# A change to a kernel

A Trainium2 kernel in raw Bass. Each change is traced through the code before it is run; then its result is given, and at the end why.

## The inputs

From the reference program:

~~~python
D_MODEL = 1024
BATCH = 1
SEQ = 256
DEPTH = 2
CHUNK = 64
N_MIXERS = 2
N_POOL_LAYERS = (DEPTH + 1) // 2
N_ATTN_LAYERS = DEPTH // 2
RMS_EPS = 1e-6
POOL_WINDOWS = (2, 4, 8, 16)
POOL_GROUPS = len(POOL_WINDOWS)
POOL_GW = D_MODEL // POOL_GROUPS
N_HEADS = 8
HEAD_DIM = 64
D_ATTN = N_HEADS * 2 * HEAD_DIM
Q_BLOCK = 128
ATTN_SCALE = HEAD_DIM ** -0.5
SUBLN_EPS = 1e-5
NEG_INF = -1e30
N_GROUPS = 4
EXPERTS_PER_GROUP = 8
N_EXPERTS = N_GROUPS * EXPERTS_PER_GROUP
TOP_K = 2
D_EXPERT = 512
DISPATCH_BLOCK = 256
kernel_name = "hybrid_pool_diffattn_hiermoe"
_drawn_inputs = setup_inputs
def setup_inputs(seed: int = 0) -> dict:
    key = jax.random.key(seed)
    ks = jax.random.split(key, 24)
    f32 = jnp.float32
    D = D_MODEL
    def nrm(k, shape, scale):
        return jax.random.normal(k, shape, f32) * scale
    return {
        "x": nrm(ks[0], (BATCH, SEQ, D), 1.0),
        "norm_mix_g": 1.0 + nrm(ks[1], (DEPTH, D), 0.02),
        "norm_ffn_g": 1.0 + nrm(ks[2], (DEPTH, D), 0.02),
        "pool_w": nrm(ks[3], (N_POOL_LAYERS, POOL_GROUPS, POOL_GW, POOL_GW), POOL_GW ** -0.5),
        "pool_scale": 1.0 + nrm(ks[4], (N_POOL_LAYERS, D), 0.02),
        "attn_wq": nrm(ks[5], (N_ATTN_LAYERS, D, D_ATTN), D ** -0.5),
        "attn_wk": nrm(ks[6], (N_ATTN_LAYERS, D, D_ATTN), D ** -0.5),
        "attn_wv": nrm(ks[7], (N_ATTN_LAYERS, D, D_ATTN), D ** -0.5),
        "attn_wo": nrm(ks[8], (N_ATTN_LAYERS, D_ATTN, D), D_ATTN ** -0.5),
        "attn_lq1": nrm(ks[9], (N_ATTN_LAYERS, HEAD_DIM), 0.1),
        "attn_lk1": nrm(ks[10], (N_ATTN_LAYERS, HEAD_DIM), 0.1),
        "attn_lq2": nrm(ks[11], (N_ATTN_LAYERS, HEAD_DIM), 0.1),
        "attn_lk2": nrm(ks[12], (N_ATTN_LAYERS, HEAD_DIM), 0.1),
        "attn_subln_g": 1.0 + nrm(ks[13], (N_ATTN_LAYERS, 2 * HEAD_DIM), 0.02),
        "moe_wg": nrm(ks[14], (DEPTH, D, N_GROUPS), D ** -0.5),
        "moe_bg": nrm(ks[15], (DEPTH, N_GROUPS), 0.01),
        "moe_we": nrm(ks[16], (DEPTH, D, N_EXPERTS), D ** -0.5),
        "moe_be": nrm(ks[17], (DEPTH, N_EXPERTS), 0.01),
        "moe_w1": nrm(ks[18], (DEPTH, N_EXPERTS, D, D_EXPERT), D ** -0.5),
        "moe_w3": nrm(ks[19], (DEPTH, N_EXPERTS, D, D_EXPERT), D ** -0.5),
        "moe_w2": nrm(ks[20], (DEPTH, N_EXPERTS, D_EXPERT, D), D_EXPERT ** -0.5),
        "final_g": 1.0 + nrm(ks[21], (D,), 0.02),
    }
def setup_inputs(seed=0):
    import zlib
    import numpy as np
    out = dict(_drawn_inputs(seed))
    spreads = {}
    factors = {'attn_lq1': 5.111,
     'attn_lk1': 8.0,
     'attn_subln_g': 10.373,
     'moe_bg': 9.282,
     'moe_be': 3.298,
     'final_g': 7.547,
     'attn_lq2': 8.0,
     'attn_lk2': 8.0}
    for name, (base, spread) in spreads.items():
        noise = np.random.default_rng([zlib.crc32(name.encode()), seed]).standard_normal(out[name].shape)
        drawn = base * np.exp(spread * noise) if base else spread * noise
        out[name] = __import__('jax').numpy.asarray(drawn.astype(out[name].dtype))
    for name, factor in factors.items():
        out[name] = (out[name] * factor).astype(out[name].dtype)
    return out
~~~

## The kernel

This version passes the check below. Parts that the changes do not touch are left out, as marked.

~~~python
import math
from contextlib import ExitStack
import numpy as np
import concourse.bass as bass
from concourse import mybir
F32 = mybir.dt.float32
I32 = mybir.dt.int32
ALU = mybir.AluOpType
ACT = mybir.ActivationFunctionType
AX = mybir.AxisListType.X
P = 128
S, D = 256, 1024
TH = S // P
KT = D // P
NH, HD = 8, 64
NG, EPG = 4, 8
NE = NG * EPG
F = 512
JT = F // P
SB = 32
NB = 2
CAP = SB * NB
PASSES = S // CAP
E4 = P // SB
GPB = 2
BODY = GPB * E4
ITERS = NE // BODY
KPR = KT // E4
NGRP = NE // E4
ACC = 4
# ... lines 31 to 37 left out
PEN = 1e30
LAM_INIT = 0.8 - 0.6 * math.exp(-0.3)
LW = P + S
NR = NG + NE
assert GPB % 2 == 0 and NGRP % 2 == 0
assert (CPE * NE) % RING == 0 and ACH % RING == 0 and (CPE * BODY) % RING == 0
C_ID, C_U, C_ONE, C_DIST = 0, P, 2 * P, 3 * P
C_IOTA = C_DIST + LW
C_PLACE = C_IOTA + CAP
C_GROUP = C_PLACE + NE
# ... lines 48 to 54 stand in the diff
    c[:, C_ID:C_ID + P] = np.eye(P)
    c[:, C_U:C_U + P] = i[:, None] < i[None, :]
    c[:, C_ONE:C_ONE + P] = 1.0
    for half, at, keys in ((0, 0, P), (1, P, S)):
        q, k = i[:, None] + half * P, np.arange(keys)[None, :]
# ... lines 60 to 63 left out
    for g, win in enumerate(WINDOWS):
        t = np.arange(S)
# ... lines 66 to 71 left out
def build(nc, x, norm_mix_g, norm_ffn_g, pool_w, pool_scale, wq, wk, wv, wo, lq1, lk1, lq2, lk2, subln_g,
          moe_wg, moe_bg, moe_we, moe_be, moe_w1, moe_w3, moe_w2, final_g, consts, out):
    with ExitStack() as ctx:
# ... lines 75 to 79 left out
        x_sb = sb("x_sb", [P, TH, D])
        h_sb = sb("h_sb", [P, TH, D])
        hT = sb("hT", [P, KT, S])
# ... lines 83 to 86 left out
        work = sb("work", [P, 6144])
        work2 = sb("work2", [P, 2304])
# ... lines 89 to 93 left out
        W = sb("W", [P, TH, NE])
        A = sb("A", [P, TH, NE])
        small = sb("small", [P, 1088])
        cnt = sb("cnt", [P, NE + NGRP + 1], I32)
        ident, upper, ones = (cst[:, c:c + P] for c in (C_ID, C_U, C_ONE))
# ... lines 99 to 104 left out
        ssq, mean_x, root_x, newt_x = (small[:, c:c + 2] for c in (0, 2, 4, 6))
# ... lines 106 to 108 left out
        we_raw = work[:, 5632:6144].rearrange("p (l n) -> p l n", l=2)
        wg_raw = work2[:, 0:64].rearrange("p (l n) -> p l n", l=2)
        band = work[:, 0:len(WINDOWS) * BW]
        pw = work[:, 1536:1536 + 2048].rearrange("p (g c d) -> p g c d", g=4, c=2)
        mixT = work[:, 3584:3584 + 2048].rearrange("p (m s) -> p m s", m=KT)
        diag = work[:, 0:S].rearrange("p (t q) -> p t q", t=TH)
        qk = work[:, 0:4096].rearrange("p (m h s) -> p m h s", m=2, h=NH)
        qT = work[:, 0:2048].rearrange("p (h s) -> p h s", h=NH)
        kT = work[:, 2048:4096].rearrange("p (h s) -> p h s", h=NH)
        v_sb = work[:, 4096:6144].rearrange("p (t n) -> p t n", t=TH)
        prob = work2[:, 0:4 * LW].rearrange("p (b c w) -> p b c w", b=2, c=2)
        aT = work2[:, 4 * LW:6 * LW].rearrange("p (b w) -> p b w", b=2)
        xg = work[:, 0:4096].rearrange("p (u k b e s) -> p u k b e s", u=2, k=KT, b=NB, e=E4)
# ... lines 122 to 138 stand in the diff
        s_x = [sem("s_x0"), sem("s_x1")]
        s_c, s_band, s_pw, s_wraw, s_rb, s_lam = (sem(n) for n in ("s_c", "s_band", "s_pw", "s_wraw", "s_rb", "s_lam"))
        s_rows = sem("s_rows")
# ... lines 142 to 148 left out
        s_x2 = sem("s_x2")
# ... lines 150 to 162 left out
        s_vs = [sem("s_vs_v"), sem("s_vs_a")]
        s_q, s_qc = sem("s_q"), sem("s_qc")
        s_k = sem("s_k")
        s_S, s_L, s_ex, s_p = sem("s_S"), sem("s_L"), sem("s_ex"), sem("s_p")
        s_m = sem("s_m")
        s_aT, s_aTc, s_o = sem("s_aT"), sem("s_aTc"), sem("s_o")
        s_osq, s_oroot, s_os = sem("s_osq"), sem("s_oroot"), sem("s_os")
        s_oT, s_oTc, s_wo = sem("s_oT"), sem("s_oTc"), sem("s_wo")
        s_ls, s_le = sem("s_ls"), sem("s_le")
        STEPS = ("onehot", "gated", "xg", "xgc", "gu", "exp", "den", "sig", "gh", "act", "actT", "y", "yc_v", "yc_a",
                 "gt", "gtc", "sc", "shift", "passed", "wl0", "wl1", "wl2")
        def moe_sems(name):
            return {k: sem(f"{name}_{k}") for k in STEPS}
        s_xg1 = [sem("xg1_0"), sem("xg1_1")]
# ... lines 177 to 182 stand in the diff
            if j < 2:
                return (moe_w1, moe_w3)[j][layer, e, :, :].rearrange("(p k) n -> p (k n)", k=KT)
            return moe_w2[layer, e, :, :].rearrange("(p j) n -> p (j n)", j=JT)
# ... lines 186 to 192 left out
        def hT_gain(number):
            return gcol[:, (1, 0, 2)[number], :]
        block = ctx.enter_context(nc.Block())
        @block.sync
        def _(sp):
# ... lines 198 to 206 left out
            for t in range(TH):
                sp.dma_start(x_sb[:, t, :], x[0, t * P:(t + 1) * P, :]).then_inc(s_x[t], 16)
# ... lines 209 to 220 left out
            for layer in range(2):
# ... lines 222 to 226 left out
                def stream(it, c):
                    e, j = divmod(c - RING, CPE)
                    sp.wait_ge(used[j], it * BODY + (layer * NE + e + 1))
# ... lines 230 to 235 left out
                fb = more[layer]
                sp.wait_ge(s_route, layer + 1)
                most = sp.value_load(cnt[0:1, NE + NGRP:NE + NGRP + 1], min_val=0, max_val=S)
                with sp.If(most > CAP):
                    sp.wait_ge(main["y"], NE * (layer + 1))
                    with sp.Fori(0, PASSES - 1) as m:
                        with sp.If(most > CAP * m + CAP):
                            with sp.Fori(0, NE) as e:
# ... lines 244 to 246 left out
                                sp.wait_ge(fb["y"], n + 1)
                                sp.sem_inc(fb["passed"], 1)
# ... lines 249 to 258 left out
        def _(pool):
            def row(dst, src):
                return pool.dma_start(dst, src.to_broadcast([P] + list(src.shape[1:])))
# ... lines 262 to 268 left out
            pool.wait_ge(s_x2, 4)
            row(gain[:, :], final_g.rearrange("(a d) -> a d", a=1)).then_inc(gain_in, 16)
        @block.tensor
        def _(pe):
# ... lines 273 to 279 stand in the diff
            def keep_clock(products, bank):
                for _ in range(products):
                    pe.matmul(ps[:, bank, :], zero, cst[:, 0:512], start=True, stop=True)
            def broadcast(r, bank):
                p = slice(32 * r, 32 * r + 1)
                for i in range(2):
                    mm = pe.matmul(ps[:, bank + i, :], ones_row[p, :], rows[p, 512 * i:512 * (i + 1)], start=True, stop=True)
                mm.then_inc(s_bc, 1)
            def wait_hT(number, t):
                for s in s_hT:
                    pe.wait_ge(s, 2 * number + t + 1)
            def route(layer, number):
# ... lines 292 to 296 left out
                for t in range(TH):
                    if t > 0 and layer == 1:
                        transposes(number, t)
                    wait_hT(number, t)
                    for k in range(KT):
                        mm = pe.matmul(ps[:, 5, t * 64:t * 64 + NR], hT[:, k, t * P:(t + 1) * P],
                                       wr[:, layer, k, :], start=(k == 0), stop=(k == KT - 1))
                mm.then_inc(s_lg, 1)
# ... lines 305 to 315 left out
            def gather(signal, u, r, bank=4, cols=slice(0, NB * P)):
                for q in range(KPR):
                    kt = KPR * r + q
                    for t in range(TH):
                        mm = pe.matmul(xg_ps(bank)[:, q, cols], h_sb[:, t, kt * P:(kt + 1) * P],
                                       onehot[:, u, t].rearrange("p b e s -> p (b e s)")[:, cols],
                                       start=(t == 0), stop=(t == TH - 1))
                mm.then_inc(signal, 1)
            def first_gather(s, placed):
                pe.wait_ge(s["onehot"], placed)
                for r in range(E4):
                    gather(s["xg"], 0, r, FIRST[r])
            def first_blocks(layer):
                pe.wait_ge(main["onehot"], layer * (NGRP + 1) + 1)
                for r in range(E4):
                    if r == E4 - 1:
                        pe.wait_ge(s_route, layer + 1)
                    gather(main["xg"], 0, r, FIRST[r], slice(0, P))
                most = pe.value_load(cnt[0:1, NE:NE + 1], min_val=0, max_val=S)
                with pe.If(most > SB):
                    pe.wait_ge(main["xgc"], (layer * (NGRP + 1) + 1) * E4)
# ... lines 337 to 343 stand in the diff
                    else:
                        with pe.If(count > SB):
                            step()
                def expert(k):
                    n1 = g * E4 + k + 1
                    count = tokens(k)
                    lo, hi = sorted((chunk(k, 0), chunk(k, 1)))
                    w = ring[:, lo:hi + 1:hi - lo, :].rearrange("p m (k n) -> p m k n", k=KT)
                    def gate_up(b, kts):
                        for kt in kts:
                            if k == 0 and b == 0 and kt % KPR == 0:
                                pe.wait_ge(s["xgc"], rounds + (kt // KPR + 1 - E4))
                            for j in range(JT):
                                mm = pe.matmul(gu_ps[SB * j:SB * (j + 1), b, :, :], xg[:, u, kt, b, k, :],
                                               w[:, :, kt, P * j:P * (j + 1)], start=(kt == 0 and b == 0),
                                               stop=(kt == KT - 1), skip_group_check=True)
                        return mm
                    gate_up(0, range(0, 4))
                    second_block(count, lambda: gate_up(1, range(0, 4)))
                    gate_up(0, range(4, 7))
                    second_block(count, lambda: gate_up(1, range(4, 8)))
                    gate_up(0, range(7, 8)).then_inc(s["gu"], 1)
                    if k == 0:
# ... lines 367 to 389 stand in the diff
                            for i in range(4):
                                mm = pe.matmul(y_ps[SB * i:SB * (i + 1), b, :], actT[:, b, SB * j:SB * (j + 1)],
                                               w[:, j, 256 * i:256 * (i + 1)], start=(j == 0 and b == 0),
                                               stop=(j == JT - 1), skip_group_check=True)
                        return mm
# ... lines 395 to 422 stand in the diff
                first_blocks(layer)
# ... lines 424 to 431 stand in the diff
                            c = CPE * (gg * E4 + k) + j
# ... lines 433 to 439 stand in the diff
                    with pe.If(most > CAP * m + CAP):
                        first_gather(fb, m * (NGRP + 1) + 1)
                        with pe.Fori(0, NGRP // 2) as pair:
                            for u in range(2):
                                g = m * NGRP + pair * 2 + u
                                def chunk(k, j, g=g):
# ... lines 446 to 452 stand in the diff
            broadcast(1, 6)
            pe.wait_ge(s_h, 2)
            pe.wait_ge(s_band, 16)
            for m in range(KT):
                at = (m // 2) * BW
                o = ps[:, m // 2, (m % 2) * S:(m % 2 + 1) * S]
                pe.matmul(o, h_sb[:, 0, m * P:(m + 1) * P], band[:, at:at + S], start=True, stop=False)
                mm = pe.matmul(o[:, P:S], h_sb[:, 1, m * P:(m + 1) * P], band[:, at + S:at + BW], start=False, stop=True)
                if m % 2 == 1:
                    mm.then_inc(s_mix, 1)
            pe.wait_ge(s_pw, 16)
            for t in range(TH):
                if t == 1:
                    pe.wait_ge(s_bcc, 1)
                for g in range(4):
                    if t == 0:
                        pe.wait_ge(s_mixT[g % 2], g // 2 + 1)
                    for c in range(2):
                        mm = pe.matmul(ps[:, 4 + 2 * t + g // 2, (g % 2) * S:(g % 2 + 1) * S],
                                       mixT[:, 2 * g + c, t * P:(t + 1) * P], pw[:, g, c, :],
                                       start=(c == 0), stop=(c == 1))
                mm.then_inc(s_po, 1)
# ... lines 475 to 477 left out
            def second_layer():
                transposes(1, 0)
                u = CPE * NE // RING + 1
                def matrix(c, kt):
                    return ring[:, c + kt // 4, :].rearrange("p (k n) -> p k n", k=4)[:, kt % 4, :]
                for t in range(TH):
                    wait_hT(1, t)
                    for kt in range(KT):
                        if t == 0 and kt % 4 == 0:
                            pe.wait_ge(loaded[kt // 4], 16 * u)
# ... lines 488 to 494 stand in the diff
                for t in range(TH):
# ... lines 496 to 504 stand in the diff
                            if h == 0 and kt % 4 == 0:
                                pe.wait_ge(loaded[2 + 2 * i + kt // 4], 16 * u)
                            mm = pe.matmul(ps[:, h % 2, i * S:(i + 1) * S], matrix(2 + 2 * i, kt)[:, h * P:(h + 1) * P],
                                           hT[:, kt, :], start=(kt == 0), stop=(kt == KT - 1))
                    mm.then_inc(s_q, 1)
                def scores(h):
                    pe.wait_ge(s_qc, h + 1)
                    if h == 0:
                        for s in s_vs:
# ... lines 514 to 516 left out
                    for queries, keys in ((slice(0, P), slice(0, P)), (slice(P, S), slice(0, S))):
                        for c in range(2):
                            r = slice(HD * c, HD * (c + 1))
                            cols = slice(queries.start, queries.start + keys.stop)
                            mm = pe.matmul(ps[:, 2 + c, cols], qT[r, h, queries], kT[r, h, keys], start=True, stop=True)
                    mm.then_inc(s_S, 1)
                def turn_weights(h):
# ... lines 524 to 529 left out
                    pe.transpose(bank[:, 2 * P:3 * P], qT[:, h, P:S], ident).then_inc(s_aT, 1)
# ... lines 531 to 539 left out
                def turn_output(h):
                    pe.wait_ge(s_os, h + 1)
                    for t in range(TH):
                        mm = pe.transpose(ps[:, 5 + h % 2, S + t * P:S + (t + 1) * P], h_sb[:, t, h * P:(h + 1) * P], ident)
                    mm.then_inc(s_oT, 1)
                def project(t, heads):
                    for h in heads:
# ... lines 547 to 549 left out
                        for i in range(2):
                            mm = pe.matmul(ps[:, 2 * t + i, :], qT[:, h, t * P:(t + 1) * P],
                                           matrix(6, h)[:, 512 * i:512 * (i + 1)], start=(h == 0), stop=(h == NH - 1))
                            if h == NH - 1:
                                mm.then_inc(s_wo, 1)
# ... lines 555 to 583 left out
                most = pe.value_load(cnt[0:1, NE + NGRP:NE + NGRP + 1], min_val=0, max_val=S)
                with pe.If(most > CAP):
                    passes(1, most)
            most = pe.value_load(cnt[0:1, NE + NGRP:NE + NGRP + 1], min_val=0, max_val=S)
# ... lines 588 to 593 left out
        def _(act_e):
            chain = [0]
            def norm(count, t, squares=None):
                squares = h_sb[:, t, :] if squares is None else squares
                if count == 0:
                    act_e.wait_ge(s_x[t], 16)
                else:
                    act_e.wait_ge(s_x2, 2 * (count - 1) + t + 1)
                one = slice(t, t + 1)
                act_e.activation(squares, x_sb[:, t, :], ACT.Square, accum_out=ssq[:, one]).then_inc(s_ssq, 1)
                act_e.wait_ge(s_ssq, 2 * count + t + 1)
                chain[0] += 1
                act_e.activation(root_x[:, one], ssq[:, one], ACT.Ln, scale=1.0 / D, bias=eps_x).then_inc(s_a, 1)
                act_e.wait_ge(s_a, chain[0])
                act_e.activation(root_x[:, one], root_x[:, one], ACT.Exp, scale=-0.5).then_inc(s_root, 1)
# ... lines 609 to 615 stand in the diff
                    kt = KPR * r + q
                    ins = act_e.mul(xg[:, u, kt].rearrange("p b e s -> p (b e s)")[:, cols], xg_ps(bank)[:, q, cols],
                                    gcol[:, 1 + layer, kt:kt + 1])
                return ins
            def gathered(s, layer, u, r, number, bank=4):
                act_e.wait_ge(s["xg"], number)
                with_gain(layer, u, r, bank, slice(0, NB * P)).then_inc(s["xgc"], 1)
            def first_gathered(s, layer, rounds):
                for r in range(E4):
                    gathered(s, layer, 0, r, rounds + r + 1, FIRST[r])
            def first_blocks_gathered(layer):
                for r in range(E4):
                    act_e.wait_ge(main["xg"], layer * (NGRP + 1) * E4 + r + 1)
                    with_gain(layer, 0, r, FIRST[r], slice(0, P)).then_inc(main["xgc"], 1)
                act_e.wait_ge(s_route, layer + 1)
                most = act_e.value_load(cnt[0:1, NE:NE + 1], min_val=0, max_val=S)
                with act_e.If(most > SB):
                    for r in range(E4):
                        act_e.wait_ge(s_xg1[layer], r + 1)
                        with_gain(layer, 0, r, FIRST[r], slice(P, 2 * P)).then_inc(s_xg1c[layer], 1)
            def group(s, layer, g, u, rounds, gates):
                for k in range(E4):
                    n1 = g * E4 + (k + 1)
# ... lines 639 to 652 stand in the diff
                    for gg in range(GPB):
                        group(main, layer, it * GPB + (layer * NGRP + gg), gg % 2,
                              it * (GPB * E4) + (layer * (NGRP + 1) + gg + 1) * E4,
                              lambda k, gg=gg: int(swapped(gg * E4 + k)))
                fb = more[layer]
                most = act_e.value_load(cnt[0:1, NE + NGRP:NE + NGRP + 1], min_val=0, max_val=S)
                with act_e.If(most > CAP):
                    with act_e.Fori(0, PASSES - 1) as m:
                        with act_e.If(most > CAP * m + CAP):
                            first_gathered(fb, layer, m * ((NGRP + 1) * E4))
                            with act_e.Fori(0, NGRP // 2) as pair:
                                for u in range(2):
                                    group(fb, layer, m * NGRP + pair * 2 + u, u, (m * (NGRP + 1) + pair * 2 + (u + 1)) * E4, lambda k: 0)
# ... lines 666 to 674 left out
            def copy_gain(number, dst, bank):
                act_e.wait_ge(s_bc, number)
                act_e.copy(dst, ps[:, bank:bank + 2, :].rearrange("p a b -> p (a b)")).then_inc(s_bcc, 1)
# ... lines 678 to 682 left out
            def normalise_tokens(layer, t):
                act_e.wait_ge(s_r, 4 * layer + t + 1)
                act_e.mul(h_sb[:, t, :].rearrange("p (k q) -> p k q", k=KT),
                          x_sb[:, t, :].rearrange("p (q k) -> p k q", k=KT), root_x[:, t:t + 1]).then_inc(s_hn, 1)
            act_e.wait_ge(gcol_in, 48)
            for t in range(TH):
                copy_hT(0, t)
                norm(1, t, work[:, 0:D])
# ... lines 691 to 696 left out
                norm(2, t)
            act_e.wait_ge(s_ls, 1)
            act_e.activation(small[:, 434:436], small[:, 432:434], ACT.Exp).then_inc(s_le, 1)
# ... lines 700 to 706 stand in the diff
            def output_root(h):
                act_e.wait_ge(s_o, h + 1)
                if h >= 1:
# ... lines 710 to 726 left out
            def copy_output(h):
                act_e.wait_ge(s_oT, h + 1)
                act_e.copy(qT[:, h, :], ps[:, 5 + h % 2, S:2 * S]).then_inc(s_oTc, 1)
# ... lines 730 to 747 left out
        def _(ve):
            chain = [0]
            def then(ins):
                chain[0] += 1
                ins.then_inc(s_v, 1)
                ve.wait_ge(s_v, chain[0])
            def newton(root, mean, factor):
                if root.shape[1] == 1:
                    then(ve.scalar_tensor_tensor(factor, root, mean, root, ALU.mult, ALU.mult))
                else:
                    then(ve.tensor_tensor(factor, root, root, ALU.mult))
                    then(ve.tensor_tensor(factor, factor, mean, ALU.mult))
                then(ve.scalar_tensor_tensor(root, factor, 1.5, root, ALU.add, ALU.mult))
            def root(count, t):
                one = slice(t, t + 1)
                ve.wait_ge(s_ssq, 2 * count + t + 1)
                then(ve.tensor_scalar(mean_x[:, one], ssq[:, one], -0.5 / D, -0.5 * RMS_EPS, ALU.mult, ALU.add))
                ve.wait_ge(s_root, 2 * count + t + 1)
                newton(root_x[:, one], mean_x[:, one], newt_x[:, one])
            def norm(count, t, g):
                root(count, t)
# ... lines 769 to 775 stand in the diff
                ve.sem_inc(s_r, 1)
            def sm(at, *shape):
                n = int(np.prod(shape))
                v = small[:, at:at + n]
                return v if len(shape) == 1 else v.rearrange("p (a b) -> p a b", a=shape[0])
            def wide(v, n):
                return v.unsqueeze(2).to_broadcast([P, v.shape[1], n])
            def numbers(n):
                return places[:, 0:n].unsqueeze(1).to_broadcast([P, TH, n])
            def first_max(vals, n, top, hit, index):
                then(ve.tensor_reduce(top, vals, AX, ALU.max))
                for t in range(TH):
                    ins = ve.scalar_tensor_tensor(hit[:, t, :], vals[:, t, :], top[:, t:t + 1], places[:, 0:n],
                                                  ALU.is_ge, ALU.mult)
                then(ins)
                then(ve.tensor_reduce(index, hit, AX, ALU.min))
            def route(layer):
                L = sm(192, TH, NR)
                hit = sm(264, TH, NE)
                M = sm(328, TH, NE)
# ... lines 796 to 803 left out
                for t in range(TH):
                    ins = ve.scalar_tensor_tensor(L[:, t, :], ps[:, 5, t * 64:t * 64 + NR], root_x[:, t:t + 1],
# ... lines 806 to 808 left out
                for t in range(TH):
                    ins = ve.tensor_scalar(M[:, t, :], group_of, gidx[:, t:t + 1], -PEN, ALU.not_equal, ALU.mult)
# ... lines 811 to 817 left out
                for t in range(TH):
                    ins = ve.scalar_tensor_tensor(A[:, t, :], places, idx2[:, t:t + 1], one1[:, t, :], ALU.is_equal, ALU.add)
                ins.then_inc(s_A, 1)
# ... lines 821 to 826 left out
                counts, most = sm(640, NE), sm(640 + NE, NGRP)
# ... lines 828 to 832 left out
            def gates(layer):
                eg, e2 = sm(400, TH, NG), sm(416, TH)
                gs, den, w1, w2 = sm(486, TH), sm(490, TH), sm(492, TH), sm(494, TH)
# ... lines 836 to 846 left out
            def place(s, gl, u):
                for t in range(TH):
                    ins = ve.tensor_tensor(onehot[:, u, t, :, :, :],
# ... lines 850 to 852 left out
                ins.then_inc(s["onehot"], 1)
            def gate_rows(s, n1, blocks, m):
                b = slice(0, blocks)
                ve.wait_ge(s["exp"], n1)
                ve.tensor_scalar(sg[:, 1, b, :], sg[:, 0, b, :], 1.0, None, ALU.add).then_inc(s["den"], 1)
                ve.wait_ge(s["den"], n1)
                ve.reciprocal(sg[:, 2, b, :], sg[:, 1, b, :]).then_inc(s["sig"], 1)
                ve.wait_ge(s["sig"], n1)
                ve.tensor_tensor(sg[:, 3, b, :], sg[:, 2, b, :], gu_ps[:, b, m, :], ALU.mult).then_inc(s["gh"], 1)
                ve.wait_ge(s["gh"], n1)
                ve.tensor_tensor(act[:, b, :], sg[:, 3, b, :], gu_ps[:, b, 1 - m, :], ALU.mult).then_inc(s["act"], 1)
                ve.wait_ge(s["act"], n1)
                for i in range(blocks):
                    ins = ve.transpose(actT[:, i, :].rearrange("p (q s) -> p q s", q=JT),
                                       act[:, i, :].rearrange("p (i q) -> p q i", q=JT))
                ins.then_inc(s["actT"], 1)
            def group(s, g, gl, u, placed, tokens, gates):
                ve.wait_ge(s["xg"], placed * E4)
                place(s, gl + 1, 1 - u)
                ve.wait_ge(s["onehot"], placed)
                for t in range(TH):
                    ins = ve.tensor_tensor(gated[:, t, :, :, :], onehot[:, u, t, :, :, :],
                                           W[:, t, bass.ds(gl * E4, E4)].unsqueeze(1).unsqueeze(3).to_broadcast([P, NB, E4, SB]),
                                           ALU.mult)
                ins.then_inc(s["gated"], 1)
                for k in range(E4):
                    n1 = g * E4 + (k + 1)
                    count = tokens(k)
                    if count is None:
                        gate_rows(s, n1, NB, gates(k))
                    else:
                        with ve.If(count > SB):
                            gate_rows(s, n1, NB, gates(k))
# ... lines 886 to 895 stand in the diff
                    for gg in range(GPB):
                        def tokens(k, gg=gg):
                            return ve.value_load(cnt[0:1, bass.ds(it * BODY + (gg * E4 + k), 1)], min_val=0, max_val=S)
                        group(main, it * GPB + (layer * NGRP + gg), it * GPB + gg, gg % 2,
                              it * GPB + (layer * (NGRP + 1) + gg + 1), tokens,
                              lambda k, gg=gg: int(swapped(gg * E4 + k)))
                fb = more[layer]
                most = ve.value_load(cnt[0:1, NE + NGRP:NE + NGRP + 1], min_val=0, max_val=S)
                with ve.If(most > CAP):
                    with ve.Fori(0, PASSES - 1) as m:
                        with ve.If(most > CAP * m + CAP):
                            ve.tensor_scalar(R[:, :, 0:NE], R[:, :, 0:NE], -float(CAP), None, ALU.add).then_inc(fb["shift"], 1)
                            ve.wait_ge(fb["shift"], m + 1)
                            place(fb, 0, 0)
                            with ve.Fori(0, NGRP // 2) as pair:
# ... lines 911 to 923 stand in the diff
            then(ve.memset(R[:, :, NE:NE + E4], 0.0))
            ve.memset(zero, 0.0).then_inc(s_z, 1)
            ve.wait_ge(s_bc, 1)
            for t in range(TH):
# ... lines 928 to 934 left out
            for t in range(TH):
                ve.wait_ge(s_po, t + 1)
                then(ve.tensor_tensor(h_sb[:, t, :], gain[:, :], ps[:, 4 + 2 * t:6 + 2 * t, :].rearrange("p a b -> p (a b)"),
                                      ALU.mult))
                ve.tensor_tensor(x_sb[:, t, :], x_sb[:, t, :], h_sb[:, t, :], ALU.add).then_inc(s_x2, 1)
# ... lines 940 to 942 left out
            for t in range(TH):
                token_factor(1, t)
            ve.wait_ge(s_c, 16)
# ... lines 946 to 952 stand in the diff
            ins.then_inc(s_diag, 1)
            ve.wait_ge(s_lam, 80)
            for i in range(2):
                then(ve.tensor_tensor(small[:, 700:764], lam4[:, 2 * i, :], lam4[:, 2 * i + 1, :], ALU.mult))
                then(ve.tensor_reduce(small[:, 432 + i:433 + i], small[:, 700:764], AX, ALU.add))
            ve.sem_inc(s_ls, 1)
            ve.wait_ge(s_le, 1)
            lam = small[:, 436:437]
            then(ve.tensor_tensor(lam, small[:, 434:435], small[:, 435:436], ALU.subtract))
            then(ve.tensor_scalar(lam, lam, LAM_INIT, None, ALU.add))
# ... lines 963 to 969 stand in the diff
            then(ve.tensor_copy(rrow[:, 1, :], ps[:, 4, 0:S]))
            def copy_queries_keys(h):
                ve.wait_ge(s_q, h + 1)
                ve.tensor_tensor(qk[:, :, h, :], ps[:, h % 2, :].rearrange("p (m s) -> p m s", m=2), rrow[:, :, :], ALU.mult)\
                  .then_inc(s_qc, 1)
            def logits(h):
                ve.wait_ge(s_S, h + 1)
                for c in range(2):
                    ve.scalar_tensor_tensor(prob[:, h % 2, c, :], dist, -(2.0 ** (-8.0 * (h + 1) / NH)),
                                            ps[:, 2 + c, 0:LW], ALU.mult, ALU.add).then_inc(s_L, 1)
                ve.wait_ge(s_L, 2 * (h + 1))
                for c in range(2):
                    for t, cols in ((0, slice(0, P)), (1, slice(P, LW))):
# ... lines 983 to 985 left out
            def weights(h):
# ... lines 987 to 991 left out
                for t, cols in ((0, slice(0, P)), (1, slice(P, LW))):
                    ins = ve.tensor_scalar(prob[:, h % 2, 1, cols], prob[:, h % 2, 1, cols], r[:, 2 + t:3 + t], None, ALU.mult)
# ... lines 994 to 999 left out
            def normalise(h):
                ve.wait_ge(s_osq, h + 1)
                then(ve.tensor_scalar(mean_o, small[:, 460:462], -0.5 / (2 * HD), -0.5 * SUB_EPS, ALU.mult, ALU.add))
                ve.wait_ge(s_oroot, h + 1)
                newton(small[:, 464:466], mean_o, newt_o)
                for t in range(TH):
                    ins = ve.scalar_tensor_tensor(h_sb[:, t, h * P:(h + 1) * P], ps[:, 5 + h % 2, t * P:(t + 1) * P],
                                                  small[:, 464 + t:465 + t], subg[:, :], ALU.mult, ALU.mult)
                ins.then_inc(s_os, 1)
            for h in range(NH + 3):
# ... lines 1010 to 1012 left out
                    logits(h - 1)
                if 3 <= h:
                    normalise(h - 3)
# ... lines 1016 to 1029 stand in the diff
        "attn_lq1", "attn_lk1", "attn_lq2", "attn_lk2", "attn_subln_g", "moe_wg", "moe_bg", "moe_we", "moe_be",
        "moe_w1", "moe_w3", "moe_w2", "final_g"]
def kernel(**inputs):
    import concourse.bacc as bacc
# ... lines 1034 to 1040 left out
    args.append(nc.dram_tensor("out_x", (1, S, D), F32, kind="ExternalOutput").ap())
# ... lines 1042 to 1044 left out
~~~

## The check

Each version is built for the chip and then run in the instruction-level simulator with its race detector on. The run must end, and the outputs must be finite and agree with the reference within bounds. A version can fail by a data race, a semaphore race, a deadlock, NaN or inf, wrong values, a read of memory that it has not written, or a refusal by the build. The simulator fills memory that was never written with NaN and refuses most reads of bytes that still belong to an earlier tile.

## Change 1, to the kernel above

~~~diff
--- before.py
+++ after.py
@@ -48,7 +48,6 @@
 C_BAND = C_GROUP + NE
 BW = S + P
 C_ALL = C_BAND + len(WINDOWS) * BW
-FILL_LAST = 1
 def shape_constants():
     c = np.zeros((P, C_ALL), np.float32)
     i = np.arange(P)
@@ -122,17 +121,17 @@
         sg = work[:, 4096:5120].rearrange("p (m b f) -> p m b f", m=4, b=NB)
         act = work[:, 5120:5376].rearrange("p (b f) -> p b f", b=NB)
         actT = work[:, 5376:5632].rearrange("p (b r) -> p b r", b=NB)
-        y = hT.rearrange("p k s -> p (k s)").rearrange("p (b n) -> p b n", b=NB)
+        y = work[:, 5632:6144].rearrange("p (b n) -> p b n", b=NB)
         onehot = work2[:, 0:1024].rearrange("p (u t b e s) -> p u t b e s", u=2, t=TH, b=NB, e=E4)
         gated = work2[:, 1024:1536].rearrange("p (t b e s) -> p t b e s", t=TH, b=NB, e=E4)
         gateT = work2[:, 1536:2048].rearrange("p (b s) -> p b s", b=NB)
         ps = ctx.enter_context(nc.psum_tensor("ps", [P, 8, 512], F32))
-        acc = ps[:, 0:4, :].rearrange("p (t n) w -> p t n w", t=TH)
+        acc = ps[:, 0:4, :].rearrange("p i (t n) -> p i t n", t=TH)
         def xg_ps(bank):
             return ps[:, bank, :].rearrange("p (k c) -> p k c", k=KPR)
         FIRST = (5, 7, 4, 6)
         gu_ps = ps[:, 5, :].rearrange("p (b m f) -> p b m f", b=NB, m=2)
-        gt_ps = ps[:, 4, :].rearrange("p (b s) -> p b s", b=NB)
+        gt_ps = ps[:, 7, :].rearrange("p (b s) -> p b s", b=NB)
         y_ps = ps[:, 6, :].rearrange("p (b n) -> p b n", b=NB)
         loaded = [sem(f"loaded{i}") for i in range(RING)]
         s_w = sem("s_w")
@@ -177,6 +176,8 @@
         s_xg1c = [sem("xg1c_0"), sem("xg1c_1")]
         main = moe_sems("m")
         more = [moe_sems("p0"), moe_sems("p1")]
+        def turned(number, t):
+            return (4, 0)[t] if number == 1 else 2 * t
         def use_before(layer):
             return layer * (CPE * NE + ACH) // RING
         def chunk_parts(layer, e, j):
@@ -273,7 +274,7 @@
             def transposes(number, t):
                 pe.wait_ge(s_x2, 2 * number + t + 1)
                 for k in range(KT):
-                    mm = pe.transpose(ps[:, 2 * t + k // 4, (k % 4) * P:(k % 4 + 1) * P],
+                    mm = pe.transpose(ps[:, turned(number, t) + k // 4, (k % 4) * P:(k % 4 + 1) * P],
                                       x_sb[:, t, :].rearrange("p (q k) -> p k q", k=KT)[:, k, :], ident)
                     if k % 4 == 3:
                         mm.then_inc(s_tr, 1)
@@ -337,7 +338,7 @@
                     for r in range(E4):
                         gather(s_xg1[layer], 0, r, FIRST[r], slice(P, 2 * P))
                     pe.wait_ge(s_xg1c[layer], E4)
-            def group(s, g, u, placed, rounds, fullest, tokens, chunk):
+            def group(s, g, u, placed, rounds, tokens, chunk):
                 def second_block(count, step):
                     if count is None:
                         step()
@@ -367,23 +368,17 @@
                         pe.wait_ge(s["onehot"], placed + 1)
                     else:
                         pe.wait_ge(s["xgc"], rounds + k)
-                    if k == 2:
-                        pe.wait_ge(s["gtc"], g + 1)
                     gather(s["xg"], 1 - u, k)
-                    if k == E4 - 1:
-                        keep_clock(FILL_LAST, 7)
-                    if k == 1:
+                    if k == 0:
                         pe.wait_ge(s["gated"], g + 1)
-                        pe.wait_ge(s["xgc"], rounds + k + 1)
-                        for b in range(NB):
-                            for t in range(TH):
-                                mm = pe.transpose(gt_ps[:, b, t * P:(t + 1) * P],
-                                                  gated[:, t, b, :, :].rearrange("p e s -> p (e s)"), ident)
-                        mm.then_inc(s["gt"], 1)
+                    for b in range(NB):
+                        for t in range(TH):
+                            mm = pe.transpose(gt_ps[:, b, t * P:(t + 1) * P],
+                                              gated[:, t, b, k, :].unsqueeze(1).to_broadcast([P, 4, SB]), ident)
+                    mm.then_inc(s["gt"], 1)
                     pe.wait_ge(s["actT"], n1)
                     if k > 0:
-                        for half in ("yc_v", "yc_a"):
-                            pe.wait_ge(s[half], n1 - 1)
+                        pe.wait_ge(s["yc_a"], n1 - 1)
                     w = ring[:, chunk(k, 2), :].rearrange("p (j n) -> p j n", j=JT)
                     def down(b, js):
                         for j in js:
@@ -395,28 +390,23 @@
                     down(0, range(0, 3))
                     second_block(count, lambda: down(1, range(0, 4)))
                     down(0, range(3, 4)).then_inc(s["y"], 1)
-                    if k == E4 - 1:
-                        keep_clock(FILL_LAST, 7)
-                def scatter(blocks):
+                    def scatter(b, t):
+                        for i in range(4):
+                            r = slice(SB * i, SB * (i + 1))
+                            mm = pe.matmul(acc[:, i, t, :], gateT[r, b, t * P:(t + 1) * P], y[r, b, :],
+                                           start=False, stop=False, skip_group_check=True)
+                        return mm
+                    def second_scatter():
+                        pe.wait_ge(s["yc_a"], n1)
+                        for t in range(TH):
+                            scatter(1, t)
+                    pe.wait_ge(s["gtc"], n1)
+                    pe.wait_ge(s["yc_v"], n1)
+                    second_block(count, second_scatter)
                     for t in range(TH):
-                        for i in range(2):
-                            for b in range(blocks):
-                                mm = pe.matmul(acc[:, t, i, :], gateT[:, b, t * P:(t + 1) * P],
-                                               y[:, b, 512 * i:512 * (i + 1)], start=False, stop=False,
-                                               skip_group_check=True)
-                            mm.then_inc(s["sc"], 1)
+                        scatter(0, t).then_inc(s["sc"], 1)
                 for k in range(E4):
                     expert(k)
-                most = fullest()
-                for half in ("yc_v", "yc_a"):
-                    pe.wait_ge(s[half], g * E4 + E4)
-                if most is None:
-                    scatter(NB)
-                else:
-                    with pe.If(most > SB):
-                        scatter(NB)
-                    with pe.Else():
-                        scatter(1)
             def experts(layer):
                 u0 = use_before(layer)
                 pe.wait_ge(s_hn, 2 * (layer + 1))
@@ -424,8 +414,6 @@
                 with pe.Fori(0, ITERS) as it:
                     for gg in range(GPB):
                         g = it * GPB + (layer * NGRP + gg)
-                        def fullest(gg=gg):
-                            return pe.value_load(cnt[0:1, bass.ds(it * GPB + (NE + gg), 1)], min_val=0, max_val=S)
                         def tokens(k, gg=gg):
                             return pe.value_load(cnt[0:1, bass.ds(it * BODY + (gg * E4 + k), 1)], min_val=0, max_val=S)
                         def chunk(k, j, gg=gg):
@@ -433,7 +421,7 @@
                             pe.wait_ge(loaded[c % RING], (it * (CPE * BODY // RING) + (u0 + c // RING + 1)) * 16)
                             return c % RING
                         group(main, g, gg % 2, it * GPB + (layer * (NGRP + 1) + gg + 1),
-                              it * (GPB * E4) + (layer * (NGRP + 1) + gg + 1) * E4, fullest, tokens, chunk)
+                              it * (GPB * E4) + (layer * (NGRP + 1) + gg + 1) * E4, tokens, chunk)
             def passes(layer, most):
                 fb = more[layer]
                 with pe.Fori(0, PASSES - 1) as m:
@@ -446,7 +434,7 @@
                                     pe.wait_ge(fb[f"wl{j}"], (g * E4 + (k + 1)) * 16)
                                     return j
                                 placed = m * (NGRP + 1) + pair * 2 + (u + 1)
-                                group(fb, g, u, placed, placed * E4, lambda: None, lambda k: None, chunk)
+                                group(fb, g, u, placed, placed * E4, lambda k: None, chunk)
             pe.wait_ge(s_z, 1)
             pe.wait_ge(s_rows, 32)
             broadcast(0, 4)
@@ -488,7 +476,7 @@
                         if t == 0 and kt == KT - 2:
                             transposes(1, 1)
                         for i in range(2):
-                            mm = pe.matmul(ps[:, 2 * t + i, :], hT[:, kt, t * P:(t + 1) * P],
+                            mm = pe.matmul(ps[:, (6, 2)[t] + i, :], hT[:, kt, t * P:(t + 1) * P],
                                            matrix(0, kt)[:, 512 * i:512 * (i + 1)], start=(kt == 0), stop=(kt == KT - 1))
                     mm.then_inc(s_vp, 1)
                 pe.wait_ge(s_diag, 1)
@@ -496,9 +484,7 @@
                     mm = pe.matmul(ps[:, 4, t * P:(t + 1) * P], ones, diag[:, t, :], start=True, stop=True)
                 mm.then_inc(s_rr, 1)
                 def queries_keys(h):
-                    if h < 2:
-                        pe.wait_ge(s_vs[1 - h], 1)
-                    else:
+                    if h >= 2:
                         pe.wait_ge(s_qc, h - 1)
                     for i in range(2):
                         for kt in range(KT):
@@ -609,7 +595,7 @@
             def copy_hT(number, t):
                 act_e.wait_ge(s_tr, 4 * number + 2 * t + 1)
                 for k in range(4):
-                    ins = act_e.mul(hT[:, k, t * P:(t + 1) * P], ps[:, 2 * t, k * P:(k + 1) * P], hT_gain(number)[:, k:k + 1])
+                    ins = act_e.mul(hT[:, k, t * P:(t + 1) * P], ps[:, turned(number, t), k * P:(k + 1) * P], hT_gain(number)[:, k:k + 1])
                 ins.then_inc(s_hT[1], 1)
             def with_gain(layer, u, r, bank, cols):
                 for q in range(KPR):
@@ -639,14 +625,10 @@
                     act_e.wait_ge(s["gu"], n1)
                     act_e.activation(sg[:, 0, :, :], gu_ps[:, :, gates(k), :], ACT.Exp, scale=-1.0).then_inc(s["exp"], 1)
                     gathered(s, layer, 1 - u, k, rounds + k + 1)
-                    if k == 1:
-                        act_e.wait_ge(s["gt"], g + 1)
-                        act_e.copy(gateT[:, :, :], gt_ps).then_inc(s["gtc"], 1)
+                    act_e.wait_ge(s["gt"], n1)
+                    act_e.copy(gateT[:, :, :], gt_ps).then_inc(s["gtc"], 1)
                     act_e.wait_ge(s["y"], n1)
-                    for i in (2, 3):
-                        ins = act_e.copy(y[SB * k:SB * (k + 1), :, 256 * i:256 * (i + 1)],
-                                         y_ps[SB * i:SB * (i + 1), :, :])
-                    ins.then_inc(s["yc_a"], 1)
+                    act_e.copy(y[:, 1, :], y_ps[:, 1, :]).then_inc(s["yc_a"], 1)
             def experts(layer):
                 first_blocks_gathered(layer)
                 with act_e.Fori(0, ITERS) as it:
@@ -700,7 +682,7 @@
             for t in range(TH):
                 act_e.wait_ge(s_vp, t + 1)
                 act_e.wait_ge(s_r, 2 + t + 1)
-                act_e.mul(v_sb[:, t, 0:512], ps[:, 2 * t, :], root_x[:, t:t + 1]).then_inc(s_vs[1], 1)
+                act_e.mul(v_sb[:, t, 0:512], ps[:, (6, 2)[t], :], root_x[:, t:t + 1]).then_inc(s_vs[1], 1)
             def copy_weights(h):
                 act_e.wait_ge(s_aT, h + 1)
                 act_e.copy(aT[:, h % 2, :], ps[:, 4 + 3 * (h % 2), 0:LW]).then_inc(s_aTc, 1)
@@ -769,7 +751,7 @@
                 ve.scalar_tensor_tensor(h_sb[:, t, :], x_sb[:, t, :], root_x[:, t:t + 1], g, ALU.mult, ALU.mult).then_inc(s_h, 1)
             def copy_hT(number, t):
                 ve.wait_ge(s_tr, 4 * number + 2 * t + 2)
-                ve.tensor_tensor(hT[:, 4:8, t * P:(t + 1) * P], ps[:, 2 * t + 1, :].rearrange("p (k s) -> p k s", k=4),
+                ve.tensor_tensor(hT[:, 4:8, t * P:(t + 1) * P], ps[:, turned(number, t) + 1, :].rearrange("p (k s) -> p k s", k=4),
                                  hT_gain(number)[:, 4:8].unsqueeze(2).to_broadcast([P, 4, P]), ALU.mult).then_inc(s_hT[0], 1)
             def token_factor(count, t):
                 root(count, t)
@@ -886,10 +868,7 @@
                         with ve.Else():
                             gate_rows(s, n1, 1, gates(k))
                     ve.wait_ge(s["y"], n1)
-                    for i in (0, 1):
-                        ins = ve.tensor_copy(y[SB * k:SB * (k + 1), :, 256 * i:256 * (i + 1)],
-                                             y_ps[SB * i:SB * (i + 1), :, :])
-                    ins.then_inc(s["yc_v"], 1)
+                    ve.tensor_copy(y[:, 0, :], y_ps[:, 0, :]).then_inc(s["yc_v"], 1)
             def experts(layer):
                 gates(layer)
                 with ve.Fori(0, ITERS) as it:
@@ -911,13 +890,17 @@
                                 for u in range(2):
                                     g = pair * 2 + u
                                     group(fb, m * NGRP + g, g, u, m * (NGRP + 1) + g + 1, lambda k: None, lambda k: 0)
-                                    ve.wait_ge(fb["sc"], ACC * (m * NGRP + g + 1))
-            def residual(t, done, before):
+                                    ve.wait_ge(fb["sc"], TH * E4 * (m * NGRP + g + 1))
+            def residual(t):
                 for i in range(2):
-                    ve.wait_ge(done, before + 2 * t + i + 1)
+                    ve.wait_ge(s_wo, 2 * t + i + 1)
                     xs = x_sb[:, t, 512 * i:512 * (i + 1)]
                     ins = ve.tensor_tensor(xs, xs, ps[:, 2 * t + i, :], ALU.add)
                 ins.then_inc(s_x2, 1)
+            def expert_residual(layer, t):
+                ve.wait_ge(main["sc"], TH * NE * (layer + 1) - TH + t + 1)
+                xs = x_sb[:, t, :].rearrange("p (i n) -> p i n", i=4)
+                ve.tensor_tensor(xs, xs, acc[:, :, t, :], ALU.add).then_inc(s_x2, 1)
             ve.memset(ones_row, 1.0)
             ve.memset(eps_x, RMS_EPS)
             ve.memset(eps_o, SUB_EPS)
@@ -946,7 +929,7 @@
             route(0)
             experts(0)
             for t in range(TH):
-                residual(t, main["sc"], ACC * (NGRP - 1))
+                expert_residual(0, t)
                 copy_hT(1, t)
                 token_factor(2, t)
                 ins = ve.tensor_scalar(diag[:, t, :], ident, root_x[:, t:t + 1], None, ALU.mult)
@@ -963,7 +946,7 @@
             then(ve.tensor_scalar(subg[:, :], subg[:, :], 1.0 - LAM_INIT, None, ALU.mult))
             for t in range(TH):
                 ve.wait_ge(s_vp, t + 1)
-                ve.tensor_scalar(v_sb[:, t, 512:1024], ps[:, 2 * t + 1, :], root_x[:, t:t + 1], None, ALU.mult)\
+                ve.tensor_scalar(v_sb[:, t, 512:1024], ps[:, (6, 2)[t] + 1, :], root_x[:, t:t + 1], None, ALU.mult)\
                   .then_inc(s_vs[0], 1)
             ve.wait_ge(s_rr, 1)
             then(ve.tensor_scalar(rrow[:, 0, :], ps[:, 4, 0:S], HD ** -0.5, None, ALU.mult))
@@ -1016,14 +999,14 @@
                 if 1 <= h <= NH:
                     weights(h - 1)
             for t in range(TH):
-                residual(t, s_wo, 0)
+                residual(t)
                 copy_hT(2, t)
                 token_factor(3, t)
             route(1)
             experts(1)
             ve.wait_ge(gain_in, 16)
             for t in range(TH):
-                residual(t, main["sc"], ACC * (2 * NGRP - 1))
+                expert_residual(1, t)
             for t in range(TH):
                 norm(4, t, gain[:, :])
 _INS = ["x", "norm_mix_g", "norm_ffn_g", "pool_w", "pool_scale", "attn_wq", "attn_wk", "attn_wv", "attn_wo",
~~~

### Trace

1. The diff, hunk by hunk.
 - `FILL_LAST` is dropped.
 - `y` moves from `hT` (2×1024 words) to `work[:, 5632:6144]` (2×256). `acc` becomes `p i t n` over banks 0-3, so bank i holds column chunk i with both token halves. `gt_ps` moves from bank 4 to bank 7.
 - `turned(number, t)` is new: for number 1, t=0 uses banks 4,5 and t=1 banks 0,1.
 - PE `group`: `fullest` goes; the gate transposes run per expert with a broadcast operand; the scatter runs per expert in 32-row tiles; the waits on `gtc`, `yc_v`, `yc_a` move.
 - PE layer 2: V products go to banks 6,7 and 2,3; `queries_keys` loses its `s_vs` wait for h<2.
 - ACT: `copy_hT`, the `gateT` copy per expert, the `y[:, 1, :]` copy, V from bank 6 or 2.
 - VE: `copy_hT`, the `y[:, 0, :]` copy, the fallback `sc` count, `residual(t)`, `expert_residual`, V from bank 7 or 3.

2. `y` in its new place. `work[:, 5632:6144]` is also `we_raw` and the tail of `v_sb`; `xg`, `sg`, `act`, `actT` end at 5632. 2×256 = 512 words fits. `v_sb` is written only after `s_vp`, whose PE matmuls follow `wait_hT(1, t)`, which needs ACT and VE past their last y copies and PE past its scatters. The reader of `we_raw` is left out; the router weights it feeds are used by `route` before any expert. No overlap is shown.

3. Gate layout. `gated[:, t, b, k, :].unsqueeze(1).to_broadcast([P, 4, SB])` is 128 tokens by 4×32 columns, so the transpose puts expert k's 32 slot gates in each of the four quadrants. `y_ps[SB*i:SB*(i+1), b, :]` holds D chunk i, so partitions 32i..32i+31 of `gateT` and `y` match: K=32, start 0/32/64/96, M=128, N=256. The output is `acc[:, i, t, :]`, bank i. Two row tiles in one bank would collide by the Trainium skill's PSUM page; here row tile i writes only bank i. Values and tile positions are right. A step-0 operand of three dims is a read of a repeated source; gate-up already passes a three-dim moving operand, though for this operand the builder's rule is not printed.

4. `gt_ps` in bank 7. `FIRST` uses bank 7 for r=1; the first expert's `gate_up` waits `xgc` up to `rounds`, and the second columns wait `s_xg1c`, so bank 7 is free. At expert 2 the transposes overwrite bank 7 after PE waited `gtc` n1=1 in expert 1. `gateT` is rewritten by ACT only after `gt` n1=2, which follows expert 1's scatters on PE, where matmuls finish in program order. This closes.

5. Is `gated` overwritten early? VE rewrites it in the next `group`, after its own wait `s["y"]` for k=3; PE issues that `y` after the k=3 transposes. Closed by `ve.wait_ge(s["y"], n1)`.

6. Reuse of `y_ps`, bank 6. Expert k>0 waits `yc_a` n1-1; `yc_v` n1-1 was waited before the previous scatter. For k=0 there is no direct wait on the previous group's `yc_a`. But PE waits `actT` n1, VE made it after `exp` n1, and ACT issues `exp` n1 behind that y copy on a strict FIFO queue. Ordered, with signalling by a later instruction on the same engine, as the two-multiply loop of `with_gain` also relies on.

7. Are the two copies of bank 6 ordered with each other? Both engines wait the same value:
 `act_e.wait_ge(s["y"], n1)` then `act_e.copy(y[:, 1, :], y_ps[:, 1, :])`;
 `ve.wait_ge(s["y"], n1)` then `ve.tensor_copy(y[:, 0, :], y_ps[:, 0, :])`.
 `y_ps` is `ps[:, 6, :]`; b=0 is columns 0-255, b=1 is 256-511 of one 2 KiB bank, and both operands span all four quadrants. At expert 1, `y`=1 releases both. ACT reaches this after its `gtc`, and PE waits for `gtc` only after `y`, so nothing delays one engine behind the other's copy. The Trainium skill's PSUM page states that ScalarE and VectorE on one bank and quadrant collide, reads against reads and disjoint columns included. The removed lines gave VE quadrants 0,1 (`for i in (0, 1)`) and ACT quadrants 2,3 (`for i in (2, 3)`), which the page allows. So this is a new unordered bank pair, at all 32 experts of each layer.

8. Semaphore count of `sc`. Each expert increments twice; a layer makes 64. `expert_residual(0, 0)` waits 2·32-2+0+1 = 63, (0,1) waits 64; layer 1 waits 127 and 128. The fallback waits 8 per group, 2·4. Counts agree.

9. What does 63 order? It is raised by the last matmul of `scatter(0, 0)` of expert 32. PE goes straight on to `scatter(0, 1)`, four matmuls into `acc[:, i, 1, :]`, columns 256-511 of banks 0-3. VE, released at 63, reads `acc[:, :, 0, :]`, columns 0-255 of the same banks 0-3, all partitions. No wait separates them: PE write against VE read in one bank. Before, `residual` waited per bank, with t=0 in banks 0,1 and t=1 in banks 2,3. Elsewhere the code shows such pairs kept apart: `first_blocks` waits `main["xgc"]` before writing columns P:2P of a bank whose columns 0:P ACT reads. This is a second conflict, in both layers.

10. Layer 2 banks. `transposes(1, 0)` writes banks 4,5 after `s_x2`=3; bank 4's last gather was read by ACT before its `gtc`, and bank 5's gate product before `actT`. `transposes(1, 1)` writes banks 0,1 after `s_x2`=4, so both residuals are read. V t=0 writes 6,7 after `wait_hT(1, 0)`, which puts ACT past its last bank 6 copy. V t=1 writes 2,3 after `s_x2`=4. `queries_keys` writes 0,1, whose transposed data both engines copied before `wait_hT(1, 1)` passed. The removed `s_vs` wait is not needed. Scores in 2,3 still wait on `s_vs` (threshold left out).

11. Deadlock? PE per expert: gather, `gt`, wait `actT`, `y`, wait `gtc` and `yc_v`, `sc`. ACT: `exp`, `xgc`, `gtc`, `yc_a`. VE: `actT`, `yc_v`. No wait needs a later item of its own chain. With count ≤ 32 the second scatter is skipped, so the stale `y[:, 1, :]` is not consumed; `y_ps` b=1 was written earlier by `broadcast(1, 6)`.

12. Weighing. Dataflow, indices and counts hold; the values would be right if access to banks were free. Two places found here leave a PSUM bank shared by two engines without order: bank 6 between ACT and VE at the first expert, and banks 0-3 between PE's t=1 scatter and VE's t=0 residual at the end of each layer. The first is met earliest if reads against reads are reported; the second is a write against a read and is left open by the wait at 63. The forecast is a PSUM bank conflict, with some doubt over how strictly disjoint columns are judged.

Verdict before the run: it fails with a data race (chance of passing: 27 in 100).

### Result

The version was refused by the build.

~~~text
AssertionError: matmul: the stationary operand (lhsT) lowers to [[2304, 128], [0, 4], [1, 32]], which must be a [K, M] pattern with exactly one free dimension (got 3 dims including the partition dim); slice or rearrange lhsT so its free dims merge (the compiler back end: "RHS AP can only have one free dimension")
  line 465, in _: experts(0)
  line 423, in experts: group(main, g, gg % 2, it * GPB + (layer * (NGRP + 1) + gg + 1),
  line 409, in group: expert(k)
  line 376, in expert: mm = pe.transpose(gt_ps[:, b, t * P:(t + 1) * P],
~~~

## Trying a fix

The message names the stationary operand of the new gate transpose. `gated[:, t, b, k, :].unsqueeze(1).to_broadcast([P, 4, SB])` lowers to `[[2304, 128], [0, 4], [1, 32]]`: 128 partitions with the 2304-word row of `work2`, a step of 0 counted 4, then 32 slots. Steps 0 and 1 cannot merge, so two free dimensions remain where a stationary operand may have one. Step 3 compared it with the moving operand of gate-up, which obeys another rule. The scatter still needs one expert's 32 gates in all four quadrants of `gateT`. A repair must make the copies through the output: four products with `ident`, each with the plain 32-column slice as stationary operand and 32 partitions of `gt_ps` as output. A materialised copy would need 512 more words per expert.

~~~diff
--- before.py
+++ after.py
@@ -374,6 +374,7 @@
                     for b in range(NB):
                         for t in range(TH):
-                            mm = pe.transpose(gt_ps[:, b, t * P:(t + 1) * P],
-                                              gated[:, t, b, k, :].unsqueeze(1).to_broadcast([P, 4, SB]), ident)
+                            for i in range(4):
+                                mm = pe.matmul(gt_ps[SB * i:SB * (i + 1), b, t * P:(t + 1) * P],
+                                               gated[:, t, b, k, :], ident, start=True, stop=True)
                     mm.then_inc(s["gt"], 1)
                     pe.wait_ge(s["actT"], n1)
~~~

The slice has one free dimension of 32, and `down` already writes 32-partition outputs in this form. Sixteen products fill all of `gt_ps`; each is a complete group, so clearing bits harms none. The last still raises `gt` once per expert, so counts hold. The main doubt is the bank sharing in steps 7 and 9, which remains: the columns are disjoint, so a race check by bytes passes it, one by bank would not. Passing is more likely than not. Chance of passing: 70 in 100.

The patched version failed with a data race.

~~~text
PsumBankConflict: PSUM bank conflict (core 0): Activation READ(ps) and the earlier DVE READ(ps) both use PSUM bank 6, partitions 0-31, and nothing orders them: the earlier instruction is DVE instruction #76 and engine Activation is only synchronized with DVE instructions through #75. Two engines may not access one 2048-byte PSUM bank within the same 32-partition quadrant at the same time, reads included and whether or not their bytes overlap (here partitions 0-127 on DVE and 0-127 on Activation): the bank is one single-ported RAM per partition and the hardware does not arbitrate. On trn2 the NEFF runs to completion and NRT reports TRAINIUM_NC_ERROR_TYPE_PSUM_COLLISION (NRT_EXEC_COMPLETED_WITH_ERR, code 1004), a colliding read can return corrupted data and a colliding Activation or DVE write is mostly dropped; measured for every pairing of a PE write, an Activation read or write and a DVE read or write in one block, clean across quadrants and across banks. Order the two with a semaphore wait, or put them on different banks. (neuron-cc's scheduler fences such pairs, in a pass concourse
~~~

### A second try, on top of the first

The build now passes the gate transposes, so the first fault is gone; it hid the conflict of step 7. The message names bank 6: `y[:, 0, :]` copied by DVE and `y[:, 1, :]` by Activation, both over partitions 0-127, both released by `y` at `n1`. Disjoint columns do not help; the lines that replaced the split by partitions set it off. The message is cut at its end. A repair must keep the readers in different quadrants: DVE takes partitions 0-63 of both blocks, Activation 64-127. PE then needs both counts before any scatter, as block 0 comes from both engines; that also frees bank 6 for the next group's first product. The same slip stands in `expert_residual`: 63 releases DVE's read while `scatter(0, 1)` writes banks 0-3, so both halves must wait for the full count.

~~~diff
--- before.py
+++ after.py
@@ -399,8 +399,8 @@
                         return mm
                     def second_scatter():
-                        pe.wait_ge(s["yc_a"], n1)
                         for t in range(TH):
                             scatter(1, t)
                     pe.wait_ge(s["gtc"], n1)
+                    pe.wait_ge(s["yc_a"], n1)
                     pe.wait_ge(s["yc_v"], n1)
                     second_block(count, second_scatter)
@@ -630,5 +630,5 @@
                     act_e.copy(gateT[:, :, :], gt_ps).then_inc(s["gtc"], 1)
                     act_e.wait_ge(s["y"], n1)
-                    act_e.copy(y[:, 1, :], y_ps[:, 1, :]).then_inc(s["yc_a"], 1)
+                    act_e.copy(y[2 * SB:P, :, :], y_ps[2 * SB:P, :, :]).then_inc(s["yc_a"], 1)
             def experts(layer):
                 first_blocks_gathered(layer)
@@ -870,5 +870,5 @@
                             gate_rows(s, n1, 1, gates(k))
                     ve.wait_ge(s["y"], n1)
-                    ve.tensor_copy(y[:, 0, :], y_ps[:, 0, :]).then_inc(s["yc_v"], 1)
+                    ve.tensor_copy(y[0:2 * SB, :, :], y_ps[0:2 * SB, :, :]).then_inc(s["yc_v"], 1)
             def experts(layer):
                 gates(layer)
@@ -900,5 +900,5 @@
                 ins.then_inc(s_x2, 1)
             def expert_residual(layer, t):
-                ve.wait_ge(main["sc"], TH * NE * (layer + 1) - TH + t + 1)
+                ve.wait_ge(main["sc"], TH * NE * (layer + 1))
                 xs = x_sb[:, t, :].rearrange("p (i n) -> p i n", i=4)
                 ve.tensor_tensor(xs, xs, acc[:, :, t, :], ALU.add).then_inc(s_x2, 1)
~~~

Partitions 0-63 and 64-127 share no quadrant, so the two copies may overlap. Both still raise their counts once per expert, and neither needs the scatter, so the added wait cannot deadlock. The residual waits for 64 and 128, reached by the last scatter of each layer. With one block the copies read block 1 of bank 6, already written by an earlier `broadcast`. What remains is a bank pair in layer 2 that rests on left-out waits; passing is likely. Chance of passing: 77 in 100.

The patched version passed the check.

The runs confirm both faults named: the gate products build, and splitting the copies by partitions clears bank 6. No run tested the wait in `expert_residual` alone, and nothing ran on a chip. The patch cures. It gives up scattering block 0 without `yc_a`, and the overlap of `scatter(0, 1)` with the first residual; the wait for `n1 - 1` is now redundant. "would need 512 more words" is false: `gated` holds 512, refillable per expert. Both sentences with "A repair must" are too strong: the copies could also be made in `gated`, and a wait or different banks would also keep two readers apart.

## Why change 1 failed

The first message gives the deciding rule. It reaches a transpose because, by the Trainium skill's TensorE page, that is a matmul with the data as one operand. Before the change `rearrange("p e s -> p (e s)")` had steps 32 and 1, which merge into 128 consecutive words.

The second rule is the PSUM page's: two engines need order, another bank or another quadrant. The removed copies, `for i in (0, 1)` and `for i in (2, 3)`, gave each engine its own quadrants.

On a chip. The build refuses this version, so no program exists and nothing reaches a chip.

The trace in hindsight. Step 3 went wrong. It compared the broadcast with gate-up's moving operand, while a transpose's data is stationary, and it left the builder's rule open. Step 12 then dropped the question, so the forecast named a data race where the build refused first. The printed stationary operands `xg[:, u, kt, b, k, :]` and `gateT[r, b, t * P:(t + 1) * P]`, each with one free dimension, were the ones to compare.

Step 7 holds: once the version could be built, the check stopped at exactly that pair. Step 9 rests on the same rule, but no run reached it unpatched; the patched version waits for the full `sc` count. Step 12's doubt over disjoint columns is settled: the check judges by bank and quadrant. Step 6 found no direct wait on the previous group's `yc_a`; that is true only where the second block is skipped, since `second_scatter` waits for `yc_a` at `n1`. In the patched version PE waits for it before every scatter.

To carry over. When a view becomes the stationary operand of a matmul, which the data of a TensorE transpose also is, check that its free dimensions merge into one; a step of 0 ahead of a 32-element run does not. When two engines access one PSUM bank, different columns do not keep them apart: order them, or give them different quadrants or different banks.
